# A change to a kernel

A Trainium2 kernel in raw Bass. Each change is traced through the code before it is run; then its result is given, and at the end why.

## The inputs

From the reference program:

~~~python
D_MODEL = 1024
BATCH = 1
SEQ = 256
DEPTH = 1
CTX_LEN = 256
GRID_W = 64
N_HEADS = 8
HEAD_DIM = 64
D_ATTN = N_HEADS * 2 * HEAD_DIM
D_HYENA = D_MODEL
SHORT_CONV = 3
FILTER_EMB = 33
FILTER_ORDER = 64
DECAY_TARGET = 1e-2
FAST_DECAY_PCT = 0.3
SLOW_DECAY_PCT = 1.5
D_FF = 2816
ROPE_THETA = 10000.0
Q_BLOCK = 128
N_MOD = 9
N_PROJ = 3 * D_HYENA + 3 * D_ATTN + 2 * D_MODEL
SPLITS = (3 * D_HYENA, 3 * D_HYENA + D_ATTN, 3 * D_HYENA + 2 * D_ATTN, 3 * D_HYENA + 3 * D_ATTN)
EPS = 1e-6
RWKV_HEAD = 64
RWKV_HEADS = 8
RWKV_DIM = RWKV_HEADS * RWKV_HEAD
W_LORA = 64
A_LORA = 64
G_LORA = 128
DECAY_SCALE = math.exp(-0.5)
LNX_EPS = 64e-5
ATT_HEADS = 8
ATT_KV_HEADS = 2
ATT_HEAD = 64
ATT_DIM = ATT_HEADS * ATT_HEAD
KV_DIM = ATT_KV_HEADS * ATT_HEAD
WINDOW = 128
BLOCK = 128
NEG_INF = -1e30
N_EXPERTS = 16
CAPACITY_FACTOR = 2
EXPERT_FF = 1024
NORM_EPS = 1e-6
RWKV_COLS = 3 * RWKV_DIM + G_LORA + 2 * W_LORA + 2 * A_LORA
_drawn_inputs = setup_inputs
def setup_inputs(seed=0):
    out = dict(first_inputs(seed))
    for name, value in second_inputs(seed + 1).items():
        if name != "x":
            out[name + "_2"] = value
    return out
def setup_inputs(seed=0):
    import zlib
    import numpy as np
    out = dict(_drawn_inputs(seed))
    spreads = {}
    factors = {'norm_g': 3.218,
     'hy_conv_b': 47.46,
     'filt_b1': 5.152,
     'filt_b2': 4.894,
     'filt_b3': 3.166,
     'filt_freq': 8.0,
     'lambda_q1': 5.025,
     'lambda_k1': 7.134,
     'subln_g': 92.349,
     'w_up_f_2': 3.54,
     'w_up_b_2': 3.886,
     'k_k_2': 200.0,
     'ln_x_b_2': 7.825,
     'attn_sink_2': 14.864,
     'a_up_f_2': 2.703,
     'a_up_b_2': 2.935,
     'k_a_2': 3.783,
     'ln_x_w_2': 2.955}
    for name, (base, spread) in spreads.items():
        noise = np.random.default_rng([zlib.crc32(name.encode()), seed]).standard_normal(out[name].shape)
        drawn = base * np.exp(spread * noise) if base else spread * noise
        out[name] = jnp.asarray(drawn.astype(out[name].dtype))
    for name, factor in factors.items():
        out[name] = (out[name] * factor).astype(out[name].dtype)
    return out
~~~

## The kernel

This version passes the check below. Parts that the changes do not touch are left out, as marked.

~~~python
import math
import numpy as np
import concourse.bass as bass
from concourse import mybir
from contextlib import ExitStack
P = 128
D = 1024
T = 256
KD = D // P
D_FF = 2816
FT = D_FF // P
N_MOD = 9
HEADS = 8
N_EXP = 16
CAP = 2 * T // N_EXP
FFT = 2 * T
SLAB = 16 * P
# ... lines 18 to 21 left out
ADA_TURN = 4
IN_TURNS = 5
# ... lines 24 to 30 left out
EX_STEPS = 42
GROUP = 4
N_GROUPS = N_EXP // GROUP
# ... lines 34 to 50 left out
DENSE = [("ffn1_in", FT), ("ffn1_out", 22), ("z", 12), ("qk", 8), ("v", 4), ("gates", 8),
         ("hyout", 4), ("daout", 4), ("wo", 8), ("ffn2_in", FT), ("ffn2_out", 22), ("rwkv", 18.5 + 12)]
# ... lines 53 to 55 left out
for _name, _count in DENSE:
    SLAB0[_name] = _at
    _at += _count
# ... lines 59 to 65 stand in the diff
          ("ffn2_in", {0: 1, 1: 1, 2: 1, 3: 1, 5: 1, 6: 1}), ("ffn2_seven", {0: 10, 1: 10, 2: 9, 3: 9}), ("ffn2_out", _rot(16)),
          ("shift", {0: 4, 1: 3, 2: 3, 3: 3, 5: 1, 6: 1}), ("kkn", {5: 1, 6: 1}), ("lora", {7: 3, 5: 3, 6: 2}),
          ("aq", {b: 1 for b in (7, 5, 6, 0, 1, 2)}), ("toks", {5: 3, 6: 3})]
# ... lines 69 to 72 left out
STAGES += [("gn", {0: 1, 1: 1, 2: 1, 3: 1, 5: 2, 6: 2}), ("batt", {0: 4, 1: 4, 5: 4, 6: 4, 7: 4}),
           ("gates2", _rot(12, (2, 3))), ("proja", _rot(8)), ("projr", _rot(8)), ("wout", _rot(16)),
           ("route", {7: 1, 0: 1, 1: 1, 2: 1}), ("htok", {5: 2, 6: 2}), ("gather0", {5: 1, 6: 1}),
           ("moe", {0: 2 * N_GROUPS, 1: 2 * N_GROUPS, 2: 2 * N_GROUPS, 3: 2 * N_GROUPS,
                     5: 3 * N_GROUPS - 1, 6: 3 * N_GROUPS - 1, 7: N_GROUPS})]
# ... lines 78 to 87 left out
    i, q_ = at
    return a * q_ + b if i is None else i * (4 * a) + (a * (2 + q_) + b)
def set_count(at, a, b=0):
    i, q_ = at
    return a * (q_ // 2) + b if i is None else i * (2 * a) + (a * (1 + q_ // 2) + b)
EARLY = (0, 1, 2, 3, 5, 6)
EARLY_PAIRS = len(EARLY) // 2
# ... lines 95 to 108 left out
def constants():
# ... lines 110 to 118 left out
    out["decay"] = decay.reshape(2, P, D).transpose(1, 0, 2).reshape(P, 2 * D).copy()
    tt = np.arange(T)[:, None].astype(np.float64)
    ff = np.arange(T)[None, :].astype(np.float64)
    re = np.cos(2 * np.pi * tt * ff / FFT)
    im = -np.sin(2 * np.pi * tt * ff / FFT)
    last = (-1.0) ** np.arange(T)
    fu = np.concatenate([re, im], axis=1)
    fu[:, T] = last
    out["Fu"] = fu.reshape(2, P, 2 * T).transpose(1, 0, 2).reshape(P, 4 * T).astype(f32)
    alt = re[:, :P].copy()
    alt[:, 0] = last
    out["Falt"] = alt.reshape(2, P, P).transpose(1, 0, 2).reshape(P, 2 * P).astype(f32)
    inv = np.concatenate([2 * re.T, 2 * im.T], axis=0) / FFT
    inv[0] = 1.0 / FFT
    inv[T] = last / FFT
    out["Finv"] = inv.reshape(4, P, T).transpose(1, 0, 2).reshape(P, 4 * T).astype(f32)
    p = np.arange(P)
    pos = np.arange(T)
# ... lines 137 to 146 stand in the diff
    headbc = np.zeros((HEADS, HEADS, P), f32)
    for j in range(HEADS):
        headsel[:, j, j] = 1.0
        headbc[j, j, :] = 1.0
    adasel = np.zeros((P, 4), f32)
    for half in range(2):
        for par in range(2):
# ... lines 154 to 160 stand in the diff
    lev = []
    for flip in (False, True):
        for lv in range(N_LEV):
# ... lines 164 to 166 left out
            lev.append(np.concatenate([full[:H, :H], full[H:, H:]], axis=0))
    q = np.arange(2)[None, :, None] * P + p[:, None, None]
    rel = np.abs(np.arange(T)[None, None, :] - q).astype(np.float64)
    dist = np.where(rel <= 128, -rel, -1e33)
# ... lines 171 to 177 stand in the diff
    return w.reshape(k // P, P, n // P, P).transpose(2, 0, 1, 3)
def slabs(b):
    b = b.reshape(-1, P, P)
    pad = -len(b) % 16
    if pad:
        b = np.concatenate([b, np.zeros((pad, P, P), b.dtype)])
    return b.reshape(-1, 16, P, P).transpose(0, 2, 1, 3).reshape(-1, P, SLAB)
def wide(w, n=256):
    return w.reshape(KD, P, -1, n).transpose(2, 1, 0, 3).reshape(-1, P, KD * n)
def k_pairs(w):
    return w.reshape(KD // 2, 2, P, D).transpose(0, 2, 1, 3).reshape(KD // 2, P, SLAB)
def cols(v):
    return v.reshape(-1, P).T
def pad_rows(v):
    return np.concatenate([v, np.zeros((P - v.shape[0], v.shape[1]), v.dtype)], axis=0)
def lay_out(inp):
# ... lines 194 to 205 left out
    qcols = np.concatenate([np.arange(1920 + 64 * h, 1920 + 64 * h + 64) for h in order])
    arows = np.concatenate([np.arange(64 * h, 64 * h + 64) for h in order])
    bq = blocks(w2[:, qcols])
    second = np.concatenate([
        *(b2[i:i + 1].reshape(-1, P, P) for i in RW_TILES), bq.reshape(-1, P, P), b2[19:37].reshape(-1, P, P),
        blocks(g["w_proj_attn_2"][0][arows]).reshape(-1, P, P), blocks(g["w_proj_rwkv_2"][0]).reshape(-1, P, P),
        *(blocks(g["w_out_2"][0]).reshape(-1, P, P) for _ in range(2))])
    dense = np.concatenate([
        slabs(f1), *(slabs(blocks(g["w_ff_out"][0, 0])) for _ in range(2)), slabs(blocks(w_in[:, :5 * D])),
        wide(w_in[:, 5 * D:6 * D]), slabs(blocks(w_in[:, 6 * D:])), slabs(blocks(g["w_hy_out"][0])),
        slabs(blocks(g["w_da_out"][0])), *(slabs(blocks(g["w_o"][0])) for _ in range(2)),
        slabs(ffn_in(g["w_ff_in"][0, 1])), *(slabs(blocks(g["w_ff_out"][0, 1])) for _ in range(2)), slabs(second)])
    assert dense.shape == (N_DENSE, P, SLAB), dense.shape
    gate, up, down = (np.stack([k_pairs(w) for w in g[n][0]]).reshape(N_GROUPS, GROUP, KD // 2, P, SLAB).swapaxes(1, 2)
                      for n in ("exp_w_gate_2", "exp_w_up_2", "exp_w_down_2"))
# ... lines 221 to 228 stand in the diff
    tokens = np.concatenate([xT, cT], axis=2).transpose(1, 0, 2).reshape(P, KD * 2 * T)
    cond = np.stack([cols(g["c"][0]), cols(g["c_ctx"])], axis=2).reshape(P, KD * 2)
    cond_wide = np.broadcast_to(np.concatenate([g["c"][0], g["c_ctx"]])[None, :], (P, 2 * D))
    def mu(v):
        return v.reshape(15, P)[RW_TILES].T
    cw = g["hy_conv_w"][0]
    parts = {
        "b_ada": cols(g["b_ada"][0]), "g": cols(g["norm_g"][0]), "cw0": cols(cw[0]), "cw1": cols(cw[1]),
        "cw2": cols(cw[2]), "cb": cols(g["hy_conv_b"][0]), "hyb": cols(g["hy_bias"][0]), "subg": cols(g["subln_g"][0]),
        "fb": np.tile(np.stack([g["filt_b1"][0], g["filt_b2"][0], g["filt_b3"][0]], axis=1), (2, 1)),
        "ffreq": np.tile(g["filt_freq"][0][:, None], (2, 1)),
        "lam": pad_rows(np.stack([g["lambda_q1"][0], g["lambda_q2"][0], g["lambda_k1"][0], g["lambda_k2"][0]], axis=1)),
        "nmix": cols(g["norm_mix_g_2"][0]), "mup": mu(g["mu_prev_2"][0]), "mun": mu(g["mu_next_2"][0]),
        "w0": np.concatenate([cols(g["w0_f_2"][0]), cols(g["w0_b_2"][0])], axis=1),
        "a0": np.concatenate([cols(g["a0_f_2"][0]), cols(g["a0_b_2"][0])], axis=1),
        "kk": cols(g["k_k_2"][0]), "ka": cols(g["k_a_2"][0]), "rk": cols(g["r_k_2"][0].reshape(-1)),
# ... lines 245 to 262 left out
def build(nc, dram, out_dram):
# ... lines 264 to 267 left out
    mult, add, sub, mx_op, mn_op = ALU.mult, ALU.add, ALU.subtract, ALU.max, ALU.min
    ds = bass.ds
    ctx = ExitStack()
    with ctx:
        def sb(name, shape):
            return ctx.enter_context(nc.sbuf_tensor(name, shape, fp32))
        def sem(name):
            return ctx.enter_context(nc.semaphore(name))
        PAGE = 2048
        N_PAGES = 23
        arena = sb("arena", [P, N_PAGES * PAGE])
        def page(at, words, a=None):
            lo = int(at * PAGE)
# ... lines 281 to 290 left out
        ex_step = [page(i, GROUP * SLAB) for i in (19, 15, 0, 11)]
        ex_flat = [page(i, SLAB) for i in EX_PAGES]
        col_sb = sb("col_sb", [P, N_COLS])
        small = sb("small", [P, N_SMALL])
# ... lines 295 to 300 left out
        ex_late = [[page(5, D), page(5.5, D)], [page(6, D), page(6.5, D)], [page(4.5, D), sil[:, :]],
                   [page(8, D), page(8.5, D)], [page(10.5, D), sq[:, :]]]
# ... lines 303 to 311 left out
        def c(name, j=0, n=1):
            return col_sb[:, COL0[name] + j:COL0[name] + j + n]
# ... lines 314 to 323 stand in the diff
        cond_v = cond_s[:, :].rearrange("p (k r) -> p k r", r=32)
        sil_v = sil[:, :].rearrange("p (s n) -> p s n", n=512)
# ... lines 326 to 334 left out
        hid1 = page(8, FT * 512, 512)
# ... lines 336 to 352 left out
        rope = page(19.5, 512, 256)
# ... lines 354 to 385 left out
        US = page(8, 15 * 256, 256)
# ... lines 387 to 441 left out
        OHT = rstd[:, T:2 * T]
# ... lines 443 to 445 left out
        hidT = page(5.5, 1024, P)
        ys4 = page(8.5, 1024)
# ... lines 448 to 453 left out
        raw_v = raw[:, :].rearrange("p (s n) -> p s n", n=256)
        ps = [ctx.enter_context(nc.psum_tensor(f"bank{i}", [P, 512], fp32)) for i in range(8)]
        slab_loaded = [sem(f"slab_loaded{i}") for i in range(RING)]
        slab_started = sem("slab_started")
        ex_loaded = [sem(f"ex_loaded{i}") for i in range(EX_RING)]
# ... lines 459 to 465 stand in the diff
        head_in = [sem(f"head_in{j}") for j in range(KD)]
        consts_in = sem("consts_in")
# ... lines 468 to 524 left out
        y_ready = sem("y_ready")
        nm_ready = sem("nm_ready")
        p_ready = sem("p_ready")
# ... lines 528 to 534 stand in the diff
        kksq_ready = sem("kksq_ready")
        ss_ready = sem("ss_ready")
        nrm_ready = sem("nrm_ready")
# ... lines 538 to 573 left out
        def take(pe, stage, b, k):
            v = FILLS[stage][b] + k
            if not (isinstance(v, int) and v == 0):
                pe.wait_ge(evac[b], v)
        def got(eng, stage, b, k):
            eng.wait_ge(full[b], FILLS[stage][b] + k + 1)
        def evacuated(eng, stage, b, k):
            eng.wait_ge(evac[b], FILLS[stage][b] + k + 1)
# ... lines 582 to 584 left out
            def do(self, ins):
                self.n += 1
                ins.then_inc(self.s, 1)
            def settle(self):
                self.eng.wait_ge(self.s, self.n)
        class Stream:
# ... lines 591 to 593 left out
            def block(self):
                first = self.at == 0
                if first:
                    s = self.slab % self.n
                    self.eng.wait_ge(self.loaded[s], 16 * (self.slab // self.n + 1) + self.turn)
# ... lines 599 to 603 left out
            def whole(self, slots):
                assert self.at == 0
                s = self.slab % self.n
                self.eng.wait_ge(self.loaded[s], 16 * (self.slab // self.n + 1) + self.turn)
# ... lines 608 to 615 left out
        def scatter_fills(i, last):
            k = i * 3 + (1 if last else 2)
            return (2, i * 2 + 1), (3, i * 2 + 1), (5, k), (6, k)
        @block.sync
        def _(sp):
            sp.dma_start(cond[:, :], dram["cond"]).then_inc(cols_in, 16)
            sp.dma_start(col_sb[:, :], dram["cols"]).then_inc(cols_in, 16)
            sp.dma_start(small[:, :], dram["small"]).then_inc(consts_in, 16)
# ... lines 624 to 636 left out
            def expert(*slots):
                for s in slots:
                    sp.dma_start(ex_flat[s], dram["experts"][s]).then_inc(ex_loaded[s], 16)
            def expert_late(n):
                for par in range(2):
                    sp.dma_start(ex_late[n][par], dram["experts"][EX_RING + n][:, par * D:par * D + D]).then_inc(ex_late_in[n], 16)
# ... lines 643 to 678 left out
            for n in range(3):
                sp.wait_ge(ex_started, 2 * GROUP)
                sp.dma_start(ex_next[n], dram["experts"][EX_RING + EX_LATE + n]).then_inc(ex_next_in[n], 16)
            def step(j, weights, used):
                sp.wait_ge(ex_started, used)
                sp.dma_start(ex_step[j], weights).then_inc(ex_step_in[j], 16)
            for j, used in enumerate((3, 4, 5, 7)):
                step(j, dram["experts_ring"][j], GROUP * used)
            rounds = (EX_STEPS - 1) // 4 - 1
            with sp.Fori(1, 1 + rounds) as i:
                for j in range(4):
                    step(j, dram["experts_ring"][ds(i * 4 + j, 1), :, :].rearrange("s p n -> (s p) n"),
# ... lines 691 to 700 stand in the diff
            sp.wait_ge(out_stored, 64)
        @block.gpsimd
        def _(pool):
# ... lines 704 to 708 left out
            for n, op in enumerate((add, sub)):
                nc.gpsimd.tensor_tensor(w4_parts[n], w4[:, 0:D], w4[:, D:2 * D], op).then_inc(w4_ready, 1)
# ... lines 711 to 781 left out
        def _(pe):
# ... lines 783 to 794 left out
            def stat(r, j, n):
                ready, used, at = sums(r)
                pe.wait_ge(ready, KD * at + j + 1)
                if j == 0:
                    pe.wait_ge(evac[4], norm_fill(r))
                mm(ps[4][:, 0:n], lhsT=ones, rhs=square_slot(r, j, n), start=j == 0, stop=j == 7)\
                    .then_inc(used if j < 7 else full[4], 1)
            def stat_of_sum(r, n):
# ... lines 803 to 805 left out
                mm(ps[4][:, 0:n], lhsT=ones, rhs=sum_slot(r, n), start=True, stop=True).then_inc(full[4], 1)
# ... lines 807 to 813 left out
            def ada_sums(stage, k, kp):
                if kp == 0:
                    take(pe, stage, 7, k)
                pe.wait_ge(head_in[4 * k + kp], 16)
                slab = head_flat[4 * k + kp]
# ... lines 819 to 851 left out
            mm(ps[5][:, 0:2], lhsT=ones[0:64, :], rhs=tiny[0:64, 0:2], start=True, stop=True).then_inc(full[5], 1)
# ... lines 853 to 864 left out
            def filter_spectrum(tiles_):
                for n in tiles_:
# ... lines 867 to 870 left out
                    for kt in range(2):
                        lhs = Falt[:, kt, :] if part == 4 else Fu[:, kt, part * P:part * P + P]
# ... lines 873 to 898 left out
            def in_plain(at, started=True):
                slot = st.slab % RING
                w, a = ring[slot], SETS[at[1] % 2][0]
                pe.wait_ge(slab_loaded[slot], 16 * (st.slab // RING + 1) + st.turn)
# ... lines 903 to 929 left out
            def ffn1_in():
# ... lines 931 to 938 left out
                pe.wait_ge(in_hid, FT)
# ... lines 940 to 945 left out
            def seven(at):
# ... lines 947 to 949 left out
                pe.wait_ge(slab_loaded[slot], 16 * (st.slab // RING + 1) + st.turn)
# ... lines 951 to 987 left out
            ffn1_in()
            for t in range(2 * KD):
                take(pe, "ffn1_out", t % 4, t // 4)
                product(ps[t % 4][:, 0:T], FT, lambda k: x_then_ctx(t, k), full[t % 4])
# ... lines 992 to 1003 stand in the diff
                take(pe, "ut", 5 + half, n // 2)
                for q_ in range(4):
# ... lines 1006 to 1008 left out
            def values(stage, s):
                slot = st.slab % RING
                pe.wait_ge(slab_loaded[slot], 16 * (st.slab // RING + 1))
# ... lines 1012 to 1019 left out
                st.slab += 1
# ... lines 1021 to 1049 left out
            def hyena_out(ks):
                for k in ks:
                    w, first = st.block()
                    ins = mm(ps[4][:, 0:T], lhsT=w, rhs=hy[:, k, :], start=k == 0, stop=k == KD - 1)
# ... lines 1054 to 1060 stand in the diff
            for hd in range(HEADS):
                if hd + 1 < HEADS:
                    scores(hd + 1)
# ... lines 1064 to 1379 left out
            for i in range(2):
                take(pe, "gn", i, 0)
                mm(ps[i][:, :], lhsT=blk, rhs=page(5.5 + 0.25 * i, 512), start=True, stop=True).then_inc(full[i], 1)
# ... lines 1383 to 1481 left out
            def gather(stage, k, i, lo=0, hi=KD):
                for f in range(lo, hi):
                    half, q_ = divmod(f, 4)
                    if q_ == 0:
                        take(pe, stage, 5 + half, k)
                    for tt in range(2):
                        ins = mm(ps[5 + half][:, q_ * P:q_ * P + P], lhsT=htok[:, tt, f * P:f * P + P],
                                 rhs=OH[:, tt, ds(i * P, P)], start=tt == 0, stop=tt == 1)
                    if q_ == 3:
                        ins.then_inc(full[5 + half], 1)
# ... lines 1492 to 1494 left out
            gather("gather0", 0, 0, 0, 6)
            def expert_slab(n):
                if n < EX_RING:
                    pe.wait_ge(ex_loaded[n], 16)
                    return ex_flat[n][:, 0:D], ex_flat[n][:, D:2 * D]
                if n < EX_RING + EX_LATE:
                    pe.wait_ge(ex_late_in[n - EX_RING], 32)
                    return ex_late[n - EX_RING]
# ... lines 1503 to 1525 stand in the diff
                                     rhs=slab[e][par][:, half * 512:half * 512 + 512],
                                     start=kp == 0 and par == 0, stop=kp == KD // 2 - 1 and par == 1)
                            if par == half == e == 0:
                                ins.then_inc(ex_started, GROUP)
                        if kp == KD // 2 - 1 and par == 1:
                            ins.then_inc(full[banks[half]], 1)
            def group(i, last=False, first=False):
                take(pe, "moe", 2, i * 2)
                take(pe, "moe", 3, i * 2)
                for kp in range(KD // 2):
                    if kp == 2:
                        if first:
                            gather("gather0", 0, 0, 6, KD)
                        pe.wait_ge(evac[6], FILLS["moe"][6] + i * 3)
                    if kp > 0:
                        group_product((0, 1), kp, xg, i, 2 * kp)
                    group_product((2, 3), kp, xg, i, 2 * kp + 1)
                pe.wait_ge(group_choice, i + 1)
                take(pe, "moe", 7, i)
# ... lines 1545 to 1547 left out
                for half in range(2):
                    evacuated(pe, "moe", 2 + half, i * 2)
                    take(pe, "moe", 5 + half, i * 3)
                    for q_ in range(4):
# ... lines 1552 to 1575 stand in the diff
                group_product((0, 1), 0, xg, i, 0)
            evacuated(pe, "gather0", 5, 0)
            gate_start(0)
            group(0, first=True)
            with pe.Fori(1, N_GROUPS - 1) as i:
                evacuated(pe, "moe", 5, i * 3 - 2)
                gate_start(i)
                group(i)
# ... lines 1584 to 1591 stand in the diff
            act.dma_start(filt, dram["filt"]).then_inc(filters_in, 16)
            act.dma_start(zT, dram["zT"]).then_inc(filters_in, 16)
            act.dma_start(w4, dram["w4"]).then_inc(w4_in, 16)
# ... lines 1595 to 1605 left out
            def root(r, n):
                act.wait_ge(full[4], norm_fill(r) + 1)
                A(sd[:, 0:n], ps[4][:, 0:n], ACT.Sqrt, bias=eps[:, 0:1], scale=1.0 / D).then_inc(evac[4], 1)
# ... lines 1609 to 1622 left out
            def filter_spectrum(tiles_):
                for n in tiles_:
                    half, part = n // 5, n % 5
                    got(act, "kdft", n % 4, n // 4)
                    A(Kspec[:, part, half * 512:half * 512 + 512], ps[n % 4][:, :], ACT.Copy,
                      scale=nobwd0 if part == 2 else 1.0).then_inc(evac[n % 4], 1)
# ... lines 1629 to 1635 left out
            act.dma_start(page(19.5, 512), dram["rope"]).then_inc(spectra_in, 16)
# ... lines 1637 to 1661 left out
            def ada_load(t, i, turn=0):
                at = i * ADA_TURN + (t + ADA_RING + turn * ADA_TURN)
                act.wait_ge(ada_used, i * (ADA_TURN + 1) + (t + 2 + turn * (ADA_TURN + 1)))
# ... lines 1665 to 1697 left out
            for t in range(1, 3):
                leave("ffn1_out", 3, y1, t, T)
            root(2, T)
            for t in range(3, KD):
                leave("ffn1_out", 3, y1, t, T)
# ... lines 1703 to 1713 left out
                    square(4, n - 4, X[:, n - 4, T:2 * T], T)
                elif n == 13:
                    root(4, T)
# ... lines 1717 to 1723 stand in the diff
            for n in range(16):
                s, tt = n // 4, n % 4
                got(act, *(("v", tt, s) if s < 3 else ("v_end", tt, 0)))
# ... lines 1727 to 1735 left out
            def exps(hd, banks):
                act.wait_ge(nm_ready, hd + 1)
                o = 4 * (hd % 2)
                for b in banks:
# ... lines 1740 to 1848 left out
            for k in range(3):
# ... lines 1850 to 1853 left out
                for b in (5, 6):
                    got(act, "toks", b, k)
                    dst = Vtok[:, b - 5, :] if k == 0 else toks[:, 2 * (k - 1) + b - 5, :]
                    A(dst, ps[b][:, :], ACT.Copy).then_inc(evac[b], 1)
# ... lines 1858 to 1863 left out
            for s in range(2):
# ... lines 1865 to 1873 left out
                for d in range(2):
                    if s:
                        got(act, "tail0", 2 + d, 0)
                    for par in range(1 + s):
                        b = 2 + 4 * d + par
                        got(act, f"wv{s}", b, 0)
                        if s:
                            dst, src = Wsb[d].rearrange("p (j r) n -> p j r n", r=2)[:, :, par, :], ps[b][:, 0:256].rearrange("p (j n) -> p j n", n=64)
                        else:
                            dst, src = Wsb[d], ps[b][:, :].rearrange("p (h n) -> p h n", n=64)
                        A(dst, src, ACT.Copy).then_inc(evac[b], 1)
# ... lines 1885 to 1941 left out
            for lo, hi in ((2, KD), (KD, 2 * KD)):
                A(gates2[:, lo:hi, :], gates2[:, lo:hi, :], ACT.Sigmoid).then_inc(gates_ready, 1)
# ... lines 1944 to 1948 left out
            for half in range(2):
# ... lines 1950 to 1957 left out
                A(sd[:, half:half + 1], ps[4][:, 0:1], ACT.Sqrt, bias=eps[:, 0:1], scale=1.0 / D).then_inc(evac[4], 1)
# ... lines 1959 to 1966 left out
            def group(i, last=False):
# ... lines 1968 to 1974 left out
                A(hidT[:, 0:4, :], ps[5][:, :].rearrange("p (k n) -> p k n", n=P), ACT.Copy).then_inc(evac[5], 1)
                got(act, "moe", 0, i * 2 + 1)
                A(ys4[:, 0:512], ps[0][:, :], ACT.Copy).then_inc(evac[0], 1)
# ... lines 1978 to 1990 left out
        def _(dve):
            V = nc.vector
# ... lines 1993 to 2012 left out
            def normalise_steps(src, dst, parts):
                scaled = []
                def step(j):
# ... lines 2016 to 2025 left out
            def normalise(src, dst, parts):
# ... lines 2027 to 2033 left out
                step = normalise_steps(src, dst, parts)
                for j in range(KD + 1):
                    step(j)
            def residual_steps(y, lo, n, gn_, src, dst):
                scaled = []
                def step(j):
# ... lines 2040 to 2042 left out
                    if j:
                        dve.wait_ge(dve_step, scaled[j - 1])
                        tt_(dst[:, j - 1, lo:lo + n], src[:, j - 1, lo:lo + n], y[:, j - 1, lo:lo + n], add).then_inc(x_ready, 1)
                return step
            def residual(stage, y, lo, n, gn_, src, dst):
# ... lines 2048 to 2050 left out
                step = residual_steps(y, lo, n, gn_, src, dst)
                for j in range(KD + 1):
                    step(j)
            def weight_sums(at, slab):
                s, slot = at[1] % 2, slab % RING
                w = ring[slot]
                turn = 0 if at[0] is None else at[0] * 16
                dve.wait_ge(slab_loaded[slot], turn + 16 * (slab // RING + 1))
# ... lines 2059 to 2087 left out
            V.tensor_copy(tiny[:, 2:4], ps[5][:, 0:2]).then_inc(evac[5], 1)
# ... lines 2089 to 2094 left out
            def ada_sums(stage, k):
                got(dve, stage, 7, k)
                V.tensor_copy(ada_rows[:, :], ps[7][:, :]).then_inc(evac[7], 1)
# ... lines 2098 to 2113 left out
            V.memset(ada_acc[:, :], 0.0).then_inc(ada_used, 1)
# ... lines 2115 to 2133 left out
            def ada_tile(t, i, turn=0, scratch=sq):
                w = ada_ring[t]
                dve.wait_ge(ada_in[t], i * 16 + 16 * (turn + 1))
                dve.wait_ge(ada_used, i * (ADA_TURN + 1) + (t + 1 + turn * (ADA_TURN + 1)))
                stt(scratch[:, :], w, 1.0, cond_wide[:, 0:D], mult, mult, accum_out=ada_acc[:, 2 * t:2 * t + 1])
                stt(w, w, 1.0, cond_wide[:, D:2 * D], mult, mult, accum_out=ada_acc[:, 2 * t + 1:2 * t + 2]).then_inc(ada_used, 1)
            def ada_bias(i, turn=0):
                first, n = i * ADA_TURN + (turn * ADA_TURN + N_HEAD_MODS * KD), ADA_TURN
                dve.wait_ge(ada_used, i * (ADA_TURN + 1) + (ADA_TURN + 1) * (turn + 1))
# ... lines 2143 to 2196 left out
            def seven_sums(at):
                s, slab = at[1] % 2, SLAB0["ffn2_in"] + EARLY_PAIRS + at[1]
                w = ring[slab % RING]
                dve.wait_ge(slab_loaded[slab % RING], at[0] * 16 + 16 * (slab // RING + 1))
# ... lines 2201 to 2251 left out
            V.reciprocal(tiny[:, 8:16], tiny[:, 8:16]).then_inc(kn_ready, 1)
# ... lines 2253 to 2260 left out
            def ada_late(n):
                turn = IN_TURNS + n // ADA_TURN
# ... lines 2263 to 2285 left out
            for n in range(24):
                b, dst = n % 4, (x0, u, zv)[n // 8][:, n % 8, :]
                dve.wait_ge(z_scaled, n + 1)
                do(stt(dst[:, 1:T], ps[b][:, 0:T - 1], c("cw0", n), dst[:, 1:T], mult, add))
                settle()
                stt(dst[:, 0:T - 1], ps[b][:, 1:T], c("cw2", n), dst[:, 0:T - 1], mult, add).then_inc(evac[b], 1)
                if n >= 16:
                    evacuated(dve, "z", b, n // 4)
                    tt_(u[:, n - 16, :], u[:, n - 16, :], dst, mult).then_inc(hyena_ready, 1)
                if n == 0:
                    inverse_root(3, T)
                    for b_ in range(4):
                        evacuated(dve, "ffn1_out", b_, 3)
# ... lines 2299 to 2301 left out
                    settle()
                if 1 <= n <= KD + 1:
# ... lines 2304 to 2322 stand in the diff
                V.tensor_copy(utok[:, kt, half * 512:half * 512 + 512], ps[5 + half][:, :]).then_inc(evac[5 + half], 1)
            for i in range(4):
                j, half = i // 2, i % 2
                o = slice(half * 512, half * 512 + 512)
# ... lines 2327 to 2383 left out
            V.reciprocal(fh[0:HEADS, 0:T], fh[0:HEADS, T:2 * T]).then_inc(hr_ready, 1)
# ... lines 2385 to 2447 left out
            def shifted(t):
                b, dst = shift_at(t)[0], US[:, t, :]
# ... lines 2450 to 2452 left out
                stt(dst[:, 0:T - 1], ps[b][:, 1:T], c("mun", t), dst[:, 0:T - 1], mult, add).then_inc(evac[b], 1)
# ... lines 2454 to 2459 left out
            def kk_sums():
# ... lines 2461 to 2465 left out
                V.tensor_copy(tiny[:, 0:1], nrm[:, 0:1]).then_inc(ss_ready, 1)
# ... lines 2467 to 2529 left out
            for s in range(2):
                for d in range(2):
                    for hd in range(HEADS):
# ... lines 2533 to 2535 left out
                        V.copy_predicated(AM[:, 8 * d + hd, :], keep_bits[:, d, :], ps[b][:, :]).then_inc(evac[b], 1)
# ... lines 2537 to 2548 left out
                for lv in range(1, N_LEV):
                    for d in range(2):
# ... lines 2551 to 2556 left out
                        for dst, b, k in ((Xw[:, 8 * d:8 * d + 8, :], bx, lv), (XT[:, 8 * d:8 * d + 8, :], bt, lv - 1)):
                            got(dve, f"inv{s}", b, k)
                            tt_(dst, dst, ps[b][:, :].rearrange("p (i n) -> p i n", n=H), sub).then_inc(evac[b], 1)
                got(dve, f"tail{s}", 3, 0)
                ts_(nU[1], ps[3][:, :].rearrange("p (h n) -> p h n", n=64), -1.0, None, mult).then_inc(evac[3], 1)
                for d in range(2):
# ... lines 2563 to 2566 left out
                    if s == 0:
                        b = 5 * d + 1
                        V.tensor_copy(w_c, y_ps).then_inc(evac[5 * d], 1)
# ... lines 2570 to 2676 left out
            for i in range(CAP // 8):
                do(V.max(top, work if i else affT))
                settle()
                if i + 1 < CAP // 8:
                    V.match_replace(work, top, work if i else affT, -1.0).then_inc(topk_round, 1)
# ... lines 2682 to 2701 left out
            V.tensor_copy(xg[:, 4:8, :], ps[6][:, :].rearrange("p (k n) -> p k n", n=P)).then_inc(evac[6], 1)
            dve.wait_ge(oh_ready, 3)
            evacuated(dve, "route", 2, 0)
            def group(i, last=False):
                for tt in range(2):
                    ins = tt_(OHW_g[:, tt, :].rearrange("p (e r) -> p e r", r=CAP), per_expert[tt][:, ds(i * GROUP, GROUP), :],
                              aff[:, tt, ds(i * GROUP, GROUP)].unsqueeze(2).to_broadcast([P, GROUP, CAP]), mult)
                ins.then_inc(group_choice, 1)
                for half in range(2):
                    o = slice(half * 512, half * 512 + 512)
                    evacuated(dve, "moe", half, i * 2)
                    got(dve, "moe", 2 + half, i * 2)
                    tt_(hid[:, o], msil[:, o], ps[2 + half][:, :], mult).then_inc(evac[2 + half], 1)
                got(dve, "moe", 7, i)
# ... lines 2716 to 2727 stand in the diff
            with dve.Fori(0, N_GROUPS - 1) as i:
                group(i)
            group(N_GROUPS - 1, last=True)
# ... lines 2731 to 2748 left out
~~~

## The check

Each version is built for the chip and then run in the instruction-level simulator with its race detector on. The run must end, and the outputs must be finite and agree with the reference within bounds. A version can fail by a data race, a semaphore race, a deadlock, NaN or inf, wrong values, a read of memory that it has not written, or a refusal by the build. The simulator fills memory that was never written with NaN and refuses most reads of bytes that still belong to an earlier tile.

## Change 1, to the kernel above

~~~diff
--- before.py
+++ after.py
@@ -59,7 +59,7 @@
 def _rot(n, banks=(0, 1, 2, 3)):
     return {b: len(range(i, n, len(banks))) for i, b in enumerate(banks)}
 STAGES = [("mlp", {5: 3}), ("lam", {5: 1}), ("ada_head", {7: 2, 6: 2}), ("w4", _rot(8)), ("kdft", _rot(10)),
-          ("norm0", {4: 1}), ("ffn1_in", {b: FT // 2 for b in range(8)}), ("ffn1_out", _rot(16)), ("z", _rot(24)), ("qk", _rot(16)), ("ut", {5: 2, 6: 2}), ("v", _rot(12)),
+          ("norm0", {4: 1}), ("ffn1_in", {b: FT // 2 for b in range(8)}), ("ffn1_out", _rot(16)), ("z", _rot(24)), ("qk", {**_rot(16), 5: 8, 6: 8}), ("ut", {5: 2, 6: 2}), ("v", _rot(12)),
           ("uspec", {0: 2, 1: 2, 2: 2, 3: 2}), ("v_end", _rot(4)), ("yinv", _rot(8)), ("gates", _rot(16)),
           ("att", {0: 8, 1: 8, 2: 8, 3: 8, 5: 8, 6: 8, 7: 8}), ("onorm", {5: 1, 0: 1, 1: 1, 2: 1, 3: 1}),
           ("daout", _rot(8)), ("wo", _rot(16)),
@@ -137,10 +137,15 @@
     invf = (f32(10000.0) ** (-np.arange(0, 32, 2, dtype=f32) / f32(32))).astype(f32)
     rc = np.where(((p % 64) // 32 == 0)[:, None], (pos // 64)[None, :], (pos % 64)[None, :]).astype(f32)
     ang = (rc * invf[p % 16][:, None]).astype(f32)
-    turn = np.where(p % 32 < 16, -1.0, 1.0).astype(f32)[:, None]
-    out["rope"] = np.concatenate([np.cos(ang), turn * np.sin(ang)], axis=1).astype(f32)
+    out["rope"] = np.concatenate([np.cos(ang), np.sin(ang)], axis=1).astype(f32)
     eye = np.eye(P, dtype=f32)
     blk = (p[:, None] // 64 == p[None, :] // 64).astype(f32)
+    perm = np.zeros((P, P), f32)
+    for m in range(P):
+        if m % 32 < 16:
+            perm[m + 16, m] = -1.0
+        else:
+            perm[m - 16, m] = 1.0
     nobwd0 = np.ones((P, 1), f32)
     nobwd0[0] = 0.0
     headsel = np.zeros((P, HEADS, HEADS), f32)
@@ -154,7 +159,7 @@
             for r in range(2):
                 adasel[32 * (2 * half + par) + r, 2 * half + r] = 1.0
     iota = np.broadcast_to(np.arange(1, CAP + 1, dtype=f32), (P, CAP))
-    out["small"] = np.concatenate([eye, np.ones((P, P), f32), blk, nobwd0, headsel.reshape(P, 64), iota, adasel], axis=1)
+    out["small"] = np.concatenate([eye, np.ones((P, P), f32), blk, perm, nobwd0, headsel.reshape(P, 64), iota, adasel], axis=1)
     out["headbc"] = headbc.reshape(HEADS, HEADS * P)
     s, u = p[:, None], p[None, :]
     keep = [np.concatenate([a, b, a, b], axis=1) for a, b in (((s < u), (s <= u)), ((s > u), (s >= u)))]
@@ -171,7 +176,7 @@
     eye2 = np.concatenate([np.eye(H), np.eye(H)], axis=0)
     out["masks"] = np.concatenate([*keep, *lev, eye2, dist.reshape(P, 2 * T)], axis=1).astype(f32)
     return out
-N_SMALL = 3 * P + 1 + 64 + CAP + 4
+N_SMALL = 4 * P + 1 + 64 + CAP + 4
 N_MASKS = 2 * 4 * P + 2 * N_LEV * H + H + 2 * T
 def blocks(w):
     k, n = w.shape
@@ -221,8 +226,9 @@
     gate_up = np.stack([gate, up], axis=2).reshape(N_GROUPS, -1, P, SLAB)
     experts = np.concatenate([gate_up, down.reshape(N_GROUPS, -1, P, SLAB)], axis=1).reshape(-1, P, SLAB)
     experts_ring = experts[EX_SINGLE:].reshape(EX_STEPS, GROUP, P, 2, D).transpose(0, 2, 1, 3, 4).copy()
-    experts_ring[-1] = experts_ring[-1].reshape(P, GROUP, 2, D).transpose(0, 2, 1, 3).reshape(P, GROUP, 2, D)
     experts_ring = experts_ring.reshape(EX_STEPS, P, GROUP * SLAB)
+    last_down = experts[-4 * GROUP:].reshape(2, 2, GROUP, P, 2, 2, D // 2)
+    experts_ring[-4:] = last_down.transpose(5, 0, 3, 1, 4, 2, 6).reshape(4, P, GROUP * SLAB)
     experts = experts[:EX_SINGLE]
     xT = g["x"][0].T.reshape(KD, P, T)
     cT = g["ctx"][0].T.reshape(KD, P, T)
@@ -314,10 +320,11 @@
         ident = small[:, 0:P]
         ones = small[:, P:2 * P]
         blk = small[:, 2 * P:3 * P]
-        nobwd0 = small[:, 3 * P:3 * P + 1]
-        headsel = small[:, 3 * P + 1:3 * P + 65].rearrange("p (h m) -> p h m", m=HEADS)
+        perm = small[:, 3 * P:4 * P]
+        nobwd0 = small[:, 4 * P:4 * P + 1]
+        headsel = small[:, 4 * P + 1:4 * P + 65].rearrange("p (h m) -> p h m", m=HEADS)
         headbc = page(19, HEADS * P, P)[0:HEADS]
-        iota = small[:, 3 * P + 65:N_SMALL - 4]
+        iota = small[:, 4 * P + 65:N_SMALL - 4]
         adasel = small[:, N_SMALL - 4:N_SMALL]
         ada_rows = sd
         mods_v = mods[:, :].rearrange("p (m j r) -> p m j r", m=N_MOD, r=2)
@@ -459,7 +466,7 @@
         ex_late_in = [sem(f"ex_late_in{i}") for i in range(EX_LATE)]
         ex_next_in = [sem(f"ex_next_in{i}") for i in range(3)]
         ex_step_in = [sem(f"ex_step_in{i}") for i in range(4)]
-        ex_last_in = sem("ex_last_in")
+        ex_last_in = [sem(f"ex_last_in{i}") for i in range(2)]
         ex_started = sem("ex_started")
         full = [sem(f"full{i}") for i in range(8)]
         evac = [sem(f"evac{i}") for i in range(8)]
@@ -528,7 +535,6 @@
         osq_ready = sem("osq_ready")
         hr_ready = sem("hr_ready")
         mix_ready = sem("mix_ready")
-        turned = sem("turned")
         us_scaled = sem("us_scaled")
         act_us = sem("act_us")
         kkr_ready = sem("kkr_ready")
@@ -691,10 +697,10 @@
                          i * (4 * GROUP) + GROUP * (4 + j))
             step(0, dram["experts_ring"][EX_STEPS - 2], GROUP * (EX_STEPS + 2))
             sp.wait_ge(ex_started, GROUP * (EX_STEPS + 3))
-            for par in range(2):
-                o = slice(par * GROUP * D, par * GROUP * D + GROUP * D)
+            for n, (lo, hi) in enumerate(((0, 2), (2, 3), (3, 4))):
+                o = slice(lo * SLAB, hi * SLAB)
                 sp.dma_start(ex_step[1][:, o], dram["experts_ring"][EX_STEPS - 1][:, o])\
-                    .then_inc(ex_last_in if par else ex_step_in[1], 16)
+                    .then_inc(ex_last_in[n - 1] if n else ex_step_in[1], 16)
             for q_ in range(4):
                 sp.wait_ge(out_ready, q_ + 1)
                 sp.dma_start(out_dram[:, 512 * q_:512 * q_ + 512], page(8 + q_ / 4, 512)).then_inc(out_stored, 16)
@@ -992,12 +998,20 @@
                 first_norms(t)
             pe.wait_ge(spectra_in, 64)
             tiles("z", 24, KD, lambda k: h1[:, k, 0:T], T, norm=1, after=ctx_norms)
+            def rotate(n):
+                evacuated(pe, "qk", n % 4, n // 4)
+                take(pe, "qk", 5 + n % 2, n // 2)
+                mm(ps[5 + n % 2][:, 0:T], lhsT=perm, rhs=raw_v[:, n % 2, :], start=True, stop=True)\
+                    .then_inc(full[5 + n % 2], 1)
             for n in range(16):
                 w_n = T if n < 8 else 512
                 if n == 8:
                     pe.wait_ge(h_ready, 3 * KD)
                 take(pe, "qk", n % 4, n // 4)
                 product(ps[n % 4][:, 0:w_n], KD, lambda k: h1[:, k, 0:w_n], full[n % 4])
+                if n:
+                    rotate(n - 1)
+            rotate(15)
             pe.wait_ge(hyena_ready, 8)
             for n in range(4):
                 kt, half = n // 2, n % 2
@@ -1054,7 +1068,8 @@
                     if first:
                         ins.then_inc(slab_started, 1)
                 return ins
-            pe.wait_ge(turned, 16)
+            evacuated(pe, "qk", 5, 7)
+            evacuated(pe, "qk", 6, 7)
             for b in range(4):
                 evacuated(pe, "v_end", b, 0)
             scores(0)
@@ -1503,23 +1518,34 @@
                 n -= EX_RING + EX_LATE
                 pe.wait_ge(ex_next_in[n], 16)
                 return ex_next[n][:, 0:D], ex_next[n][:, D:2 * D]
-            def step_slabs(i, step, final):
+            def step_slabs(i, step):
                 if isinstance(i, int):
                     i, step = 0, 12 * i + step
                     if step < EX_SINGLE // GROUP:
                         return [expert_slab(GROUP * step + e) for e in range(GROUP)]
                 turn, j = divmod(step - EX_SINGLE // GROUP, 4)
                 pe.wait_ge(ex_step_in[j], i * 48 + 16 * (turn + 1))
-                if final:
-                    return [[ex_step[j][:, (GROUP * par + e) * D:(GROUP * par + e) * D + D] for par in range(2)]
-                            for e in range(GROUP)]
                 return [[ex_step[j][:, (2 * e + par) * D:(2 * e + par) * D + D] for par in range(2)]
                         for e in range(GROUP)]
-            def group_product(banks, kp, lhs, i, step, final=False):
-                slab = step_slabs(i, step, final)
+            def last_down(half):
+                take(pe, "moe", half, (N_GROUPS - 1) * 2 + 1)
+                for kp in range(KD // 2):
+                    turn, j = divmod(EX_STEPS - 4 + 2 * half + kp // 2, 4)
+                    if kp % 2 == 0:
+                        pe.wait_ge(ex_step_in[j], 16 * (turn + 1))
+                    for par in range(2):
+                        if half and kp == KD // 2 - 1:
+                            pe.wait_ge(ex_last_in[par], 16)
+                        for e in range(GROUP):
+                            o = ((kp % 2 * 2 + par) * GROUP + e) * (D // 2)
+                            ins = mm(ps[half][32 * e:32 * e + 32, :], lhsT=hidT[:, 2 * kp + par, CAP * e:CAP * e + CAP],
+                                     rhs=ex_step[j][:, o:o + D // 2], start=kp == par == 0, stop=kp == KD // 2 - 1 and par == 1)
+                            if kp % 2 == par == e == 0:
+                                ins.then_inc(ex_started, GROUP)
+                ins.then_inc(full[half], 1)
+            def group_product(banks, kp, lhs, i, step):
+                slab = step_slabs(i, step)
                 for par in range(2):
-                    if final and par:
-                        pe.wait_ge(ex_last_in, 16)
                     for half in range(2):
                         for e in range(GROUP):
                             ins = mm(ps[banks[half]][32 * e:32 * e + 32, :], lhsT=lhs[:, 2 * kp + par, CAP * e:CAP * e + CAP],
@@ -1552,24 +1578,38 @@
                         f = 4 * half + q_
                         ins = nc.tensor.transpose(ps[5 + half][:, q_ * P:q_ * P + P], hid[:, f * P:f * P + P], ident)
                     ins.then_inc(full[5 + half], 1)
+                def scatter(half):
+                    evacuated(pe, "moe", half, i * 2 + 1)
+                    evacuated(pe, "moe", 7, i)
+                    for n in (2 * half, 2 * half + 1):
+                        b, k = scatter_fills(i, last)[n]
+                        take(pe, "moe", b, k)
+                        for q_ in range(2):
+                            dt = 2 * n + q_
+                            ins = mm(ps[b][:, q_ * T:q_ * T + T], lhsT=ys4[:, dt * P:dt * P + P],
+                                     rhs=OHT, start=True, stop=True)
+                        ins.then_inc(full[b], 1)
+                if last:
+                    for half in range(2):
+                        evacuated(pe, "moe", 5 + half, i * 3)
+                    last_down(0)
+                    scatter(0)
+                    for j in range(4):
+                        stat(15, j, T)
+                    last_down(1)
+                    scatter(1)
+                    for j in range(4, KD):
+                        stat(15, j, T)
+                    return
                 take(pe, "moe", 0, i * 2 + 1)
                 take(pe, "moe", 1, i * 2 + 1)
                 for kp in range(KD // 2):
                     if kp % 2 == 0:
                         evacuated(pe, "moe", 5 + kp // 2, i * 3)
-                    group_product((0, 1), kp, hidT, i, 8 + kp, last and kp == 3)
-                if not last:
-                    gather("moe", i * 3 + 1, i + 1)
-                evacuated(pe, "moe", 0, i * 2 + 1)
-                evacuated(pe, "moe", 1, i * 2 + 1)
-                evacuated(pe, "moe", 7, i)
-                for n, (b, k) in enumerate(scatter_fills(i, last)):
-                    take(pe, "moe", b, k)
-                    for q_ in range(2):
-                        dt = 2 * n + q_
-                        ins = mm(ps[b][:, q_ * T:q_ * T + T], lhsT=ys4[:, dt * P:dt * P + P],
-                                 rhs=OHT, start=True, stop=True)
-                    ins.then_inc(full[b], 1)
+                    group_product((0, 1), kp, hidT, i, 8 + kp)
+                gather("moe", i * 3 + 1, i + 1)
+                scatter(0)
+                scatter(1)
             def gate_start(i):
                 take(pe, "moe", 0, i * 2)
                 take(pe, "moe", 1, i * 2)
@@ -1584,8 +1624,6 @@
             evacuated(pe, "moe", 5, 3 * N_GROUPS - 5)
             gate_start(N_GROUPS - 1)
             group(N_GROUPS - 1, last=True)
-            for j in range(KD):
-                stat(15, j, T)
         @block.scalar
         def _(act):
             A = nc.scalar.activation
@@ -1717,7 +1755,7 @@
             for n in range(16):
                 got(act, "qk", n % 4, n // 4)
                 if n >= 2:
-                    act.wait_ge(turned, n - 1)
+                    evacuated(act, "qk", 5 + n % 2, n // 2 - 1)
                 if n >= 8:
                     A(kT[:, n - 8, T:2 * T], ps[n % 4][:, T:2 * T], ACT.Copy)
                 A(raw_v[:, n % 2, :], ps[n % 4][:, 0:T], ACT.Copy).then_inc(evac[n % 4], 1)
@@ -2304,19 +2342,17 @@
                     ctx_residual(n - 1)
                 elif 14 <= n <= 14 + KD:
                     ctx_normalise(n - 14)
-            halves_swapped = [(lane + 16) % 32 for lane in range(32)]
             for n in range(16):
+                b = 5 + n % 2
                 dst = q_sb[:, n, :] if n < 8 else kT[:, n - 8, 0:T]
-                evacuated(dve, "qk", n % 4, n // 4)
+                got(dve, "qk", b, n // 2)
                 if n >= 2:
-                    dve.wait_ge(turned, n - 1)
+                    evacuated(dve, "qk", b, n // 2 - 1)
                 r = rt[:, (n % 2) * T:(n % 2) * T + T]
-                do(V.stream_shuffle(r, raw_v[:, n % 2, :], halves_swapped))
+                do(tt_(r, ps[b][:, 0:T], rope[:, 1, :], mult))
                 do(tt_(dst, raw_v[:, n % 2, :], rope[:, 0, :], mult))
                 settle()
-                do(tt_(r, r, rope[:, 1, :], mult))
-                settle()
-                tt_(dst, dst, r, add).then_inc(turned, 1)
+                tt_(dst, dst, r, add).then_inc(evac[b], 1)
             for n in range(4):
                 kt, half = n // 2, n % 2
                 got(dve, "ut", 5 + half, kt)
@@ -2716,12 +2752,16 @@
                 V.tensor_copy(OHT, ps[7][:, 0:T]).then_inc(evac[7], 1)
                 got(dve, "moe", 6, i * 3)
                 V.tensor_copy(hidT[:, 4:8, :], ps[6][:, :].rearrange("p (k n) -> p k n", n=P)).then_inc(evac[6], 1)
-                got(dve, "moe", 1, i * 2 + 1)
-                V.tensor_copy(ys4[:, 512:1024], ps[1][:, :]).then_inc(evac[1], 1)
+                def second_half_out():
+                    got(dve, "moe", 1, i * 2 + 1)
+                    V.tensor_copy(ys4[:, 512:1024], ps[1][:, :]).then_inc(evac[1], 1)
                 if not last:
+                    second_half_out()
                     got(dve, "moe", 6, i * 3 + 1)
                     V.tensor_copy(xg[:, 4:8, :], ps[6][:, :].rearrange("p (k n) -> p k n", n=P)).then_inc(evac[6], 1)
                 for n, (b, k) in enumerate(scatter_fills(i, last)):
+                    if last and n == 2:
+                        second_half_out()
                     got(dve, "moe", b, k)
                     tt_(x[:, 2 * n:2 * n + 2, :], x[:, 2 * n:2 * n + 2, :], ps[b][:, :].rearrange("p (j n) -> p j n", n=T),
                         add).then_inc(evac[b], 1)
~~~

### Trace

1. Hunks in order.
- STAGES: "qk" gains 8 fills each on banks 5 and 6.
- constants: the rope sine loses its sign; a new 128x128 `perm` enters `small`; N_SMALL goes from 485 to 613 words.
- lay_out: the last four ring steps are re-laid by output half.
- Views of `small` shift by P. `ex_last_in` becomes a list of two; `turned` goes (semaphore total unchanged).
- sync: step 41 arrives in three DMAs.
- PE: `rotate`; scores wait on banks 5/6; `last_down`, `scatter`; `group` reordered for the last group; `stat(15, ...)` moved inside it.
- ACT: the qk wait changes from `turned` to evac 5/6.
- DVE: the shuffle becomes a PSUM read; the last group's second `ys4` copy is delayed to n == 2.

2. Offsets in `small`. eye, ones, blk, perm take 0..511, nobwd0 is 512, headsel 513..576, iota 577..608 (`4 * P + 65:N_SMALL - 4` is 577:609), adasel 609..612. The concatenation has the same order. Growth is 512 bytes per partition; the total cannot be formed, since the other allocations are left out.

3. Is the rotation the same function? `mm` gives out[m] = sum over p of perm[p,m]*raw[p]. For m%32 < 16 that is -raw[m+16], otherwise raw[m-16]. The old code shuffled by (lane+16)%32 and multiplied by sine with sign -1 for p%32 < 16. Row 0: -raw[16]*sin both ways. Row 16: raw[0]*sin both ways. Equal.

4. qk protocol, first trips. PE: product 0 into bank 0, product 1 into bank 1, then `rotate(0)`: waits evac[0] for qk fill 0 (ACT wrote raw_v[0]), takes bank 5 fill 0, increments full[5]. DVE n=0: `got(dve, "qk", 5, 0)`, reads ps[5] and raw_v[0]. Its direct wait on evac[0] is gone; does anything order ACT's write before the raw_v read? PE waited on that evac before the matmul whose completion raises full[5], so the order holds through PE. The rope load is likewise covered: PE passed `pe.wait_ge(spectra_in, 64)` before.
ACT n=2: `evacuated(act, "qk", 5 + n % 2, n // 2 - 1)` is bank 5 fill 0, raised by DVE's final add, which is after DVE read raw_v[0] and, through full[5], after PE read it. Overwriting slot 0 is ordered.

5. Middle and last trips. n=9: ACT waits bank 6 fill 3, that is n=7; correct. DVE n=9: `got` bank 6 fill 4, and `evacuated` fill 3 protects rt slot 1. Within a trip, both products go through `do` and `settle` precedes the add. evac[b] comes from the add, which follows the settled PSUM read. `rotate(15)` uses bank 6 fill 7, the eighth. The table says 8 each. "ut" then takes 5/6 at FILLS moved by 8, so PE waits for the last rotations to be evacuated.

6. Is there a cycle? Product n needs evac of n-4. ACT copy n needs DVE's n-2, which needs `rotate(n-2)`, issued after product n-1. All earlier. At n == 8 PE waits `h_ready`, produced in DVE's z loop (ctx_normalise up to n = 22), before DVE enters the qk loop. No cycle. The DVE instruction has one PSUM tensor input, so the PSUM skill page's limit of one PSUM tensor input is met. Output 256 fp32 fits a bank.

7. Scores: `evacuated(pe, "qk", 5, 7)` and `6, 7` cover trips 14 and 15; DVE's earlier adds precede them, and their completion is chained by the per-bank waits. This replaces `turned` >= 16.

8. Re-laid weights. `experts[-16:]` are the last group's down slabs in order kp, e. Reshape axes are kp//2, kp%2, e, p, par, half, col; `transpose(5, 0, 3, 1, 4, 2, 6)` gives half, kp//2, p, kp%2, par, e, col. 2*2*4*512 = 8192 = GROUP*SLAB. The reader uses step 38 + 2*half + kp//2 and offset ((kp%2*2+par)*4+e)*512. half=1, kp=3, par=0, e=2: step 41, offset 5120; the layout agrees. `experts` is truncated only afterwards.

9. Arrival. rounds = 41//4 - 1 = 9, so ring steps 0..39 give each slot 160; step 40 lifts slot 0 to 176, and the first part of step 41 lifts slot 1 to 176. Reader: 38 gives turn 9, j 2, wait 160; 39 gives j 3, 160; 40 gives j 0, 176; 41 gives j 1, 176. Part one covers words 0..4095, which is kp%2 = 0. Part two is 4096..6143, kp=3 par 0, `ex_last_in[0]`. Part three is par 1, `ex_last_in[1]`. Each has its own semaphore, as the DMA skill page advises for DMAs in flight together.

10. Reload of slots. Step 40 waits ex_started >= 176 = 4*44: global steps 0..43 started, ring 37 included, so ring 36 in slot 0 is finished. Step 41 waits 180: ring 38 started, by `kp % 2 == par == e == 0` in `last_down(0)` at kp 0. That needs only step 38, already requested. Four increments of GROUP remain, as before. No cycle.

11. `last_down` accumulation. `start=kp == par == 0` is true only for kp 0, par 0, for each e, on a separate 32-partition quadrant; stop at kp 3, par 1. The TensorE page's completion in program order lets the last matmul's full[half] stand for all. hidT is ready: both `evacuated(pe, "moe", 5 + half, i * 3)` precede it.

12. Last group, i=3. `last_down(0)` takes bank 0 fill 7. ACT copies ps[0] to ys4[:, 0:512]. `scatter(0)` waits that and OHT, fills banks 2 and 3 at fill 7, reading dt 0..3, inside ys4's first half. DVE: n=0, 1 add into x without needing bank 1; then at n == 2 `second_half_out` waits full[1]. PE `scatter(1)` waits evac[1], then fills banks 5, 6 at k = 10, reading dt 4..7. moe bank 5 totals 3*4-1 = 11, indices 0..10; correct.

13. Can `stat(15, 0..3)` before `last_down(1)` hang? It needs squares of x tiles 0..3. DVE updates those before waiting for full[1]. If the squares are made after each x update on ACT, nothing there waits for bank 1. ACT's remaining lines in `group` are left out. If some engine made squares 0..3 only after all of x, this would hang; no printed line shows that. The DVE group, which is printed whole to its end, makes none.

14. Does an early square overwrite live data? `last_down(1)` still reads hidT (page 5.5..6), ex_step[0] and ex_step[1] (pages 19..22 and 15..18). The address of the slots for round 15 is left out. The `out` store uses pages 8..9, over ys4, but output depends on full[4] from j = 7, issued after `scatter(1)`. OHT occupies rstd[:, T:2T] and the root follows all stats. Bank 4 accumulates over j 0..7 with start only at j 0; work in other banks between does not disturb it.

15. Non-last groups: gather, then scatter(0), scatter(1) give the same fills in the same order; the waits on evac 0 and 1 are only split. DVE calls `second_half_out` at the old place. The sequence of ys4 writes and reads is unchanged.

16. Weighing: layout, counts and orders all agree in the printed lines. The riskiest new access is PE's early read of squares 0..3 ahead of `last_down(1)`; `if last and n == 2: second_half_out()` is what frees DVE to produce x first, with the square lines on ACT left out. For the rotation, `evacuated(pe, "qk", n % 4, n // 4)` closes the raw_v read. A pass is expected.

Verdict before the run: it passes the check (chance of passing: 85 in 100).

### Result

The version passed the check. It also gave the right result on a Trainium2 chip.

## Why change 1 passed

A near version failed with a semaphore race:

~~~text
SemaphoreRace: PE (I-6995) waits for semaphore $133 ex_last_in >= 16, which can be met by SP (I-262) (incremented it to 16) and also by SP (I-263) (incremented it to 32): on hardware the wait may pass after either.
~~~

From that version to this one:

~~~diff
--- before.py
+++ after.py
@@ -467,5 +467,5 @@
         ex_next_in = [sem(f"ex_next_in{i}") for i in range(3)]
         ex_step_in = [sem(f"ex_step_in{i}") for i in range(4)]
-        ex_last_in = sem("ex_last_in")
+        ex_last_in = [sem(f"ex_last_in{i}") for i in range(2)]
         ex_started = sem("ex_started")
         full = [sem(f"full{i}") for i in range(8)]
@@ -701,5 +701,5 @@
                 o = slice(lo * SLAB, hi * SLAB)
                 sp.dma_start(ex_step[1][:, o], dram["experts_ring"][EX_STEPS - 1][:, o])\
-                    .then_inc(ex_last_in if n else ex_step_in[1], 16)
+                    .then_inc(ex_last_in[n - 1] if n else ex_step_in[1], 16)
             for q_ in range(4):
                 sp.wait_ge(out_ready, q_ + 1)
@@ -1536,5 +1536,5 @@
                     for par in range(2):
                         if half and kp == KD // 2 - 1:
-                            pe.wait_ge(ex_last_in, 16 * (par + 1))
+                            pe.wait_ge(ex_last_in[par], 16)
                         for e in range(GROUP):
                             o = ((kp % 2 * 2 + par) * GROUP + e) * (D // 2)
~~~

The easiest place to break was the arrival of ring step 41. It now lands through three DMAs. The first raises `ex_step_in[1]` to 176; the other two feed `last_down(1)` at kp 3, par 0 and par 1.

The near version put those two DMAs on one `ex_last_in` and waited `16 * (par + 1)`. For par 0 that is `>= 16`. The message names this wait on PE (I-6995) and says SP (I-262) and SP (I-263) can each meet it. Both DMAs are issued with no wait between them. The DMA skill page says completion is not FIFO per issuing engine, and that increments of two DMAs in flight on one semaphore can fill each other's count. PE could then read words 4096 to 6143 before they landed.

In this version `.then_inc(ex_last_in[n - 1] if n else ex_step_in[1], 16)` and `pe.wait_ge(ex_last_in[par], 16)` give each part its own semaphore, so each 16 has a single source. The first part is safe too: its predecessor on `ex_step_in[1]` brought the count to 160, and PE had waited for that load before ring step 37 ran, which `pe`'s `ex_started` increments prove before step 41 is issued.

The deciding rule comes from the message and the DMA skill page.

The trace in hindsight. The forecast was right. Step 9 decided it: it recounted 160 and 176, placed the parts at words 0 to 4095, 4096 to 6143 and the rest, and gave each late part its own semaphore. Step 10 closed the reuse of slots 0 and 1 with 176 and 180. Steps 13 and 14 rested on left-out lines: the making of the squares on ACT and the addresses of their slots. The pass settles both for the checker, and the chip run gave the right result.

To carry over. When one load is cut into several DMAs in flight together and the consumer waits for each part, check that every part has its own semaphore. A wait for 16 on a semaphore that two of them raise does not say which part landed.
